# A change to a kernel

A Trainium2 kernel in Tile. Each change is traced through the code before it is run; then its result is given, and at the end why.

## The inputs

From the reference program:

~~~python
D_MODEL = 1024
BATCH = 1
SEQ = 1024
DEPTH = 1
DEC_BATCH = 8
DEC_SEQ = 8
PAST_LEN = 8192
PAGE_SIZE = 128
SSD_EXPAND = 2
SSD_WIDTH = SSD_EXPAND * D_MODEL
SSD_HEAD_DIM = 64
SSD_HEADS = SSD_WIDTH // SSD_HEAD_DIM
SSD_GROUPS = 8
SSD_HEADS_PER_GROUP = SSD_HEADS // SSD_GROUPS
SSD_STATE = 128
SSD_CONV = 4
SSD_CHUNK = 128
SSD_CONV_DIM = SSD_WIDTH + 2 * SSD_GROUPS * SSD_STATE
S5_WIDTH = D_MODEL
S5_GROUP_SIZE = 16
S5_GROUPS = S5_WIDTH // S5_GROUP_SIZE
S5_STATE = 64
DT_MIN = 0.001
DT_MAX = 0.1
NORM_EPS = 1e-6
PROJ_SIZES = (SSD_WIDTH, SSD_CONV_DIM, SSD_HEADS, S5_WIDTH, S5_WIDTH, D_MODEL, D_MODEL)
PROJ_DIM = sum(PROJ_SIZES)
kernel_name = 'hybrid_ssd_s5_gated_decode_step'
_first_inputs = setup_inputs
_narrow_inputs = setup_inputs
~~~

The reference program's inputs, by name, type and shape:

~~~text
x_prompt: float32 [1, 1024, 1024]
x_sample: float32 [8, 8, 1024]
state_conv: float32 [1, 8, 3, 4096]
state_ssm: float32 [1, 8, 32, 64, 128]
state_s5_re: float32 [1, 8, 64, 64]
state_s5_im: float32 [1, 8, 64, 64]
norm_w: float32 [1, 1024]
w_in: float32 [1, 1024, 10272]
conv_w: float32 [1, 4, 4096]
conv_b: float32 [1, 4096]
dt_bias: float32 [1, 32]
A_log: float32 [1, 32]
D_ssd: float32 [1, 32]
ssd_norm_w: float32 [1, 2048]
w_down_ssd: float32 [1, 2048, 1024]
lam_re: float32 [1, 64, 64]
lam_im: float32 [1, 64, 64]
log_dt: float32 [1, 64]
B_re: float32 [1, 64, 64, 16]
B_im: float32 [1, 64, 64, 16]
C_re: float32 [1, 64, 16, 64]
C_im: float32 [1, 64, 16, 64]
D_s5: float32 [1, 1024]
w_glu: float32 [1, 1024, 1024]
b_glu: float32 [1, 1024]
w_down_s5: float32 [1, 1024, 1024]
w_out: float32 [1, 1024, 1024]
final_norm_w: float32 [1024]
~~~

## The kernel

This version passes the check below. Parts that the changes do not touch are left out, as marked.

~~~python
import math
from contextlib import ExitStack
from itertools import chain
import numpy as np
import concourse.bacc as bacc
import concourse.bass as bass
import concourse.tile as tile
from concourse import mybir
from concourse.bass_utils import run_bass_kernel_spmd
F32 = mybir.dt.float32
F32R = mybir.dt.float32r
I32 = mybir.dt.int32
AF = mybir.ActivationFunctionType
ALU = mybir.AluOpType
MUL, ADD, SUB, MAX, MIN = ALU.mult, ALU.add, ALU.subtract, ALU.max, ALU.min
P = 128
TOK = 1088
BLOCKS = ((0, 512), (512, 288), (800, 288))
HALF, QTR = 544, 272
RAW, SQ = 4, 5
RATE_S5 = 1.57
BEFORE = (0, 0, 0, 0, 0, 0, 1, 1, 1, 1, 1, 1, 1, 1, 1, 1, 1, 1)
BESIDE = (2, 1, 1, 1, 2, 1, 1, 2, 1, 1, 3, 1, 2, 1, 1, 0, 2, 1)
AFTER = (2, 1, 2, 2, 1, 2, 2, 1, 2, 2, 1, 2, 3, 0, 0)
WARM = 8
EPS = 1e-6
NOSYNC = mybir.DependencyInfo(mybir.DependencyClass.NoSync, mybir.DependencyReason.DATA)
NEG = -1e30
STORES = {2: ((0, 2), (2, 4), (4, 6), (6, 8)), 5: ((0, 1), (5, 6), (1, 3), (6, 7), (3, 5), (7, 8))}
W_GLU, W_DS5, W_DSSD, W_OUT = 80, 88, 96, 112
C_ID, C_TRI, C_NEG, C_STRI, C_SNEG, C_SBLK, C_EYE, C_ONE, C_R4, C_S3, C_S4 = 0, 128, 256, 384, 448, 512, 576, 592, 720, 724, 728
NCONST = 760
K_NW, K_CW, K_CB, K_SNW, K_BG, K_DS, K_D5, K_DTB, K_AL, K_FW = 0, 8, 136, 168, 184, 192, 208, 216, 248, 280
NPACK = 288
class Ordered:
    def __init__(self, tc, engine):
        self.tc, self.engine, self.last, self.filler = tc, engine, None, None
        self.every, self.count = 1, 0
    def __getattr__(self, name):
        f = getattr(self.engine, name)
        def call(*args, **kw):
            ins = f(*args, **kw).ins
            if self.last is not None:
                self.tc.add_manual_dep(ins, self.last.name, NOSYNC, reason="order")
            self.last = ins
            self.count += 1
            if self.filler and self.count % self.every == 0:
                filler, self.filler = self.filler, None
                next(filler, None)
                self.filler = filler
        return call
class Kernel:
    def __init__(self, ctx, tc, a):
        self.ctx, self.tc, self.a, self.nc = ctx, tc, a, tc.nc
        self.n = 0
        self.pe = Ordered(tc, tc.nc.tensor)
        self.sync0 = Ordered(tc, tc.nc.sync)
        self.side = []
        self.credit = 0.0
        self.sums = self.s0 = None
    def pool(self, name, side=None, **kw):
        p = self.tc.tile_pool(name=name, bufs=1, side=side, reuse_waits="tile", **kw)
        return p
    def name(self, s):
        self.n += 1
        return f"{s}_{self.n}"
    def t(self, pool, shape, tag, bufs=1, dt=F32):
        return pool.tile(shape, dt, tag=tag, bufs=bufs, name=self.name(tag))
    def mm(self, *args, **kw):
        self.pe.matmul(*args, **kw)
    def tr(self, *args):
        self.pe.transpose(*args)
    def psum(self, tag):
        bufs = {"d": 3, "t": 2, "y": 2, "s": 1}[tag]
        return self.pp.tile([P, 512], F32, tag=tag, bufs=bufs, name=self.name("ps" + tag))
# ... lines 76 to 78 left out
        V.tensor_scalar(y.bitcast(I32), v.bitcast(I32), 1, None, op0=ALU.logical_shift_right)
# ... lines 80 to 84 left out
        for _ in range(3):
# ... lines 86 to 91 left out
    def rsqrt(self, pool, v, shape, tag, V=None):
        for y in self.rsqrt_steps(pool, v, shape, tag, V or self.nc.vector):
            pass
        return y
    def weights(self, idx, sync=None, S=None, V=None, cut=0):
        nc = self.nc
        raw = self.t(self.wp, [P, 8, P], "raw", 2)
        hi = self.t(self.wp, [P, 8, P], "whi", 2, F32R)
        lo = self.t(self.wp, [P, 8, P], "wlo", 2, F32R)
        (sync or nc.sync).dma_start(raw, self.a["wt"][idx])
        if S is None:
            for part in (slice(0, cut), slice(cut, 8)) if cut else (slice(0, 8),):
                self.split([x[:, part] for x in (hi, lo, raw)], nc.scalar, nc.vector)
        return hi, lo, raw
    @staticmethod
    def split(w, S, V):
        hi, lo, raw = w
        S.copy(hi, raw)
        V.tensor_tensor(lo, raw, hi.bitcast(F32), op=SUB)
    def dense(self, idx, xh, xl, evac, blocks=BLOCKS, w=None, mid=None):
        wh, wl, _ = w or self.weights(idx)
        n = 8
        for bi, (b0, nb) in enumerate(blocks):
            ps = self.psum("d")
            for k in range(n):
                if mid and k == 4:
                    mid()
                for j, (l, m) in enumerate(((wh, xh), (wl, xh), (wh, xl))):
                    self.mm(ps[:, :nb], l[:, k], m[k][:, b0:b0 + nb],
                            start=k == 0 and j == 0, stop=k == n - 1 and j == 2)
            evac(bi, b0, nb, ps[:, :nb])
            yield nb * len(blocks) / TOK if len(blocks) > 1 else 1
    def drive(self, main, rate=0.0):
        for part in main:
            self.credit += next(rate, 1) if hasattr(rate, "__next__") else rate * (part or 1)
            while self.credit >= 1:
                self.credit -= 1
                self.stage()
    def stage(self):
        while self.side:
            try:
                next(self.side[0])
                return True
            except StopIteration:
                self.side.pop(0)
        return False
    def flush(self):
        while self.stage():
            pass
        self.credit = 0.0
    def cmul_steps(self, E, tmp, shape, ore, oim, ar, ai, br, bi, tag="cm"):
        for o, x, y, op in ((ore, br, bi, SUB), (oim, bi, br, ADD)):
            t1 = self.t(tmp, shape, tag + "1")
            t2 = self.t(tmp, shape, tag + "2")
            E.tensor_tensor(t1, ar, x, op=MUL)
            yield
            E.tensor_tensor(t2, ai, y, op=MUL)
            yield
            E.tensor_tensor(o, t1, t2, op=op)
            yield
    def cmul(self, *args, **kw):
        for _ in self.cmul_steps(*args, **kw):
            pass
    def setup(self):
# ... lines 156 to 158 left out
        self.sg = ctx.enter_context(self.pool("stage", side="left"))
        self.pp = ctx.enter_context(self.pool("psum", space=bass.MemoryType.PSUM))
        self.dp = ctx.enter_context(self.tc.tile_pool(name="dram", bufs=1, space=bass.MemoryType.DRAM))
        self.cn = self.t(self.cp, [P, NCONST], "cn")
# ... lines 163 to 169 left out
        for nm, sh in (("cs", [32, TOK]), ("yz", [16, P, TOK]), ("ssq", [8, TOK]), ("rs", [8, TOK]),
                       ("dt", [P, TOK]), ("sz5", [8, P, TOK]), ("ta", [8, P, TOK]), ("tb", [8, P, TOK]), ("mb", [8, P, TOK])):
            self.d[nm] = [self.dp.tile(sh[1:], F32, tag=f"{nm}{i}", name=f"d_{nm}{i}") for i in range(sh[0])] \
                if len(sh) == 3 else self.dp.tile(sh, F32, tag=nm, name=f"d_{nm}")
    def zt(self):
        return self.t(self.sg, [P, 512], "zt", 3)
    def norm_in(self, tiles, dst, V, params):
        nc, a, pk = self.nc, self.a, self.pk
        S, G = Ordered(self.tc, nc.scalar), Ordered(self.tc, nc.gpsimd)
        sync = self.sync0
        self.hh = [self.t(self.hp, [P, TOK], f"hh{k}", dt=F32R) for k in range(8)]
        self.hl = [self.t(self.hp, [P, TOK], f"hl{k}", dt=F32R) for k in range(8)]
        ws, bank, raw = {}, {}, {}
        W = HALF // 4
        nw = lambda k: pk[:, K_NW + k:K_NW + k + 1]
        sl = lambda h: slice(HALF * h, HALF * h + HALF)
        part = lambda h, b: slice(HALF * h + QTR * b, HALF * h + QTR * b + QTR)
        def weight(j, cuts=(0, 8)):
            ws[j] = [self.t(self.wp, [P, 8, P], tag, 2, dt) for tag, dt in (("whi", F32R), ("wlo", F32R), ("raw", F32))]
            for k in zip(cuts, cuts[1:]):
                sync.dma_start(ws[j][2][:, slice(*k)], a["wt"][tiles[j]][:, slice(*k)])
                yield
        def weight_split(j, k0, k1):
            wh, wl, wr = (x[:, k0:k1] for x in ws[j])
            S.copy(wh, wr)
            V.tensor_tensor(wl, wr, wh.bitcast(F32), op=SUB)
        def product(j, h, k):
            wh, wl, _ = ws[j]
            for b in range(2):
                if k == 0:
                    bank[j, h, b] = self.psum("tdyddtyd"[4 * h + 2 * (j % 2) + b])
                for i, (l, m) in enumerate(((wh, self.hh), (wl, self.hh), (wh, self.hl))):
                    self.mm(bank[j, h, b][:, :QTR], l[:, k], m[k][:, part(h, b)], start=k + i == 0, stop=k == 7 and i == 2)
        def pair(j, h, lag):
            for k in range(8 + lag):
                if k < 8:
                    product(j, h, k)
                if k >= lag:
                    product(j + 1, h, k - lag)
                for jj, kk in ((j, k), (j + 1, k - lag)):
                    if kk == 7:
                        for b in range(2):
                            ps = bank[jj, h, b][:, :QTR]
                            if jj < RAW:
                                raw[jj, h, b] = self.t(p0, [P, QTR], "z", 12)
                                S.copy(raw[jj, h, b], ps)
                            else:
                                self.silu_evac(dst[jj], HALF * h + QTR * b, ps)
                yield
        def some(g, n):
            for _ in range(n):
                next(g, None)
        with ExitStack() as st:
            p0 = st.enter_context(self.pool("p0", side="left"))
            wu = self.t(p0, [P, P], "wu")
            G.memset(wu, 0.0)
            on = self.t(p0, [P, 32], "on")
            S.activation(on, wu[:, :32], AF.Copy, bias=1.0)
            acc = [self.psum("s"), None]
            for _ in range(WARM):
                self.mm(acc[0][:, :P], wu, wu, start=True, stop=True)
            xr, sq, half = {}, {}, {}
            rsb = self.t(p0, [P, TOK], "rsb")
            total = [self.t(p0, [P, HALF], "total", 2) for _ in range(2)]
            def load(h, k):
                xr[h, k] = self.t(p0, [P, HALF], "x", 16)
                sync.dma_start(xr[h, k], a["xt"][:, k, sl(h)])
            def split_hi(k, h):
                S.activation(self.hh[k][:, sl(h)], xr[h, k], AF.Copy, scale=nw(k))
            def split_lo(k, h):
                V.scalar_tensor_tensor(self.hl[k][:, sl(h)], xr[h, k], nw(k), self.hh[k][:, sl(h)].bitcast(F32), op0=MUL, op1=SUB)
            def square(k, h, E, into=None):
                t = sq[h, k] = self.t(p0, [P, HALF], "sq", SQ) if k or into is None else into
                if E is S:
                    S.activation(t, xr[h, k], AF.Square)
                else:
                    E.tensor_tensor(t, xr[h, k], xr[h, k], op=MUL)
                if k and into is not None:
                    G.tensor_tensor(into, into, t, op=ADD)
            def add(h, t, first, last):
                if first:
                    acc[h] = acc[h] or self.psum("s")
                for j in range(4):
                    self.mm(acc[h][32 * j:32 * j + 32, :W], on, t[:, W * j:W * j + W], start=first, stop=last)
            def norms(h):
                v = self.t(p0, [P, W], "v")
                V.tensor_scalar(v, acc[h][:, :W], 1.0 / 1024, EPS, op0=MUL, op1=ADD)
                rs = self.rsqrt(p0, v, [P, W], "r", V)
                half[h] = self.t(p0, [P, 4, W], "sq", SQ)
                V.tensor_tensor(half[h], rs.unsqueeze(1).to_broadcast([P, 4, W]),
                                self.cn[:, C_R4:C_R4 + 4].unsqueeze(2).to_broadcast([P, 4, W]), op=MUL)
            def spread(h, b):
                ps = self.psum("s")
                self.mm(ps[:, :QTR], self.ones, half[h][:, 2 * b:2 * b + 2].rearrange("p j w -> p (j w)"), start=True, stop=True)
                S.copy(rsb[:, part(h, b)], ps[:, :QTR])
            def steps(h, b, tag):
                ps = self.psum(tag)[:, :QTR]
                for k in range(8):
                    j = k % 4
                    self.mm(ps[32 * j:32 * j + 32], wd[:, k], xr[h, k][:, QTR * b:QTR * b + QTR], start=k < 4, stop=k > 3)
                o = self.zt()[:, :QTR]
                V.tensor_tensor(o, ps, rsb[:, part(h, b)], op=MUL)
                sync.dma_start(self.d["dt"][:, part(h, b)], o)
            def gates(h, js):
                todo = []
                for j in js:
                    for b in range(2):
                        z, th = raw[j, h, b], self.zt()[:, :QTR]
                        G.tensor_tensor(z, z, rsb[:, part(h, b)], op=MUL)
                        S.activation(th, z, AF.Tanh, scale=0.5)
                        todo.append((z, th, dst[j][:, part(h, b)]))
                        if len(todo) > 1:
                            gate(*todo.pop(0))
                        yield
                gate(*todo.pop())
            def gate(z, th, out):
                V.scalar_tensor_tensor(z, th, 1.0, z, op0=ADD, op1=MUL)
                sync.dma_start(out, z)
            def finish(h):
                def scale(k):
                    (G if h and k in (1, 3, 5, 6, 7) else V).tensor_tensor(xr[h, k], xr[h, k], rsb[:, sl(h)], op=MUL)
                scale(0)
                scale(1)
                for k in range(8):
                    if k < 6:
                        scale(k + 2)
                    split_hi(k, h)
                    split_lo(k, h)
                    yield
            w0 = weight(0, (0, 2, 8))
            sync.dma_start(pk[:, :8], a["pk"][:, :8])
            load(0, 0)
            next(w0)
            load(0, 1)
            next(w0)
            for k in range(2, 8):
                if k == 3:
                    some(weight(1), 1)
                load(0, k)
            sync.dma_start(self.cn, a["cn"])
            sync.dma_start(pk[:, 8:], a["pk"][:, 8:])
            for k in range(8):
                load(1, k)
            wd = self.t(p0, [P, 8, 32], "wd")
            sync.dma_start(wd, a["wdt"])
            split_hi(0, 0)
            weight_split(0, 0, 2)
            split_lo(0, 0)
            split_hi(1, 0)
            split_lo(1, 0)
            weight_split(0, 2, 8)
            for k in range(2, 8):
                if k == 4:
                    S.copy(ws[1][0], ws[1][2])
                split_hi(k, 0)
                split_lo(k, 0)
                if k == 4:
                    V.tensor_tensor(ws[1][1], ws[1][2], ws[1][0].bitcast(F32), op=SUB)
            for k in range(8):
                square(k, 0, S if k in (3, 5, 7) else G, total[0])
            for k in range(8):
                split_hi(k, 1)
                split_lo(k, 1)
            for k in range(4):
                square(k, 1, G, total[1])
            G.tensor_tensor(wd, wd, pk[:, K_NW:K_NW + 8].unsqueeze(2).to_broadcast([P, 8, 32]), op=MUL)
            A = pair(0, 0, 4)
            some(A, 18)
            some(weight(2), 1)
            some(weight(3), 1)
            A = pair(0, 1, 2)
            for k in range(10):
                some(A, 1)
                if k == 2:
                    add(0, total[0], True, True)
                    next(params)
                    V.filler = params
                    norms(0)
                if k in (7, 8):
                    spread(0, k - 7)
                if k == 7:
                    for kk in range(4, 8):
                        square(kk, 1, S if kk % 2 else G)
                    weight_split(2, 0, 2)
                    weight_split(2, 2, 8)
            some(A, 9)
            weight_split(3, 0, 2)
            weight_split(3, 2, 8)
            steps(0, 0, "d")
            A = pair(2, 0, 4)
            gt = gates(0, (0, 1))
            for k in range(12):
                some(A, 1)
                if k == 1:
                    add(1, total[1], True, False)
                    for kk in range(4, 8):
                        add(1, sq[1, kk], False, kk == 7)
                    norms(1)
                some(gt, 1)
                if k in (7, 8):
                    spread(1, k - 7)
                if k == 10:
                    steps(0, 1, "d")
            some(A, 9)
            V.every = 8
            fA = finish(0)
            gt = chain(gates(1, (0, 1)), gates(0, (2, 3)), gates(1, (2, 3)))
            A = pair(2, 1, 4)
            some(weight(4), 1)
            some(weight(5), 1)
            for k in range(12):
                some(A, 1)
                if k in (3, 8):
                    steps(1, k == 8, "s")
                if k == 7:
                    weight_split(4, 0, 2)
                    weight_split(4, 2, 8)
                some(fA, 1)
                some(gt, k < 5)
            some(A, 9)
            weight_split(5, 0, 2)
            weight_split(5, 2, 8)
            V.every = 1
            for _ in finish(1):
                pass
            V.every = 99
            some(gt, 99)
        V.filler = None
        yield
        for h in range(2):
            yield from pair(4, h, 4)
    def decays(self, p):
        nc, pk, cn = self.nc, self.pk, self.cn
        V, S = nc.vector, nc.scalar
        W = 288
        keep = lambda nm, w=W: self.t(p, [P, w], nm)
        self.dt, self.ncs, self.dec = keep("dt"), keep("ncs"), keep("dec")
        self.etot, self.etots = keep("etot", 256), keep("etots", 256)
        dts = self.t(p, [P, 1115], "xc", 8)
        b1, b2 = (self.t(p, [P, TOK], "ysb", 2) for _ in range(2))
        nc.sync.dma_start(dts[:, :TOK], self.d["dt"])
        yield
        ps = self.psum("t")
        for c in range(9):
            n = P if c < 8 else 64
            self.mm(ps[:n, c * 32:(c + 1) * 32], dts[:, c * P:c * P + n], self.cn[:, C_S4:C_S4 + 32], start=True, stop=True)
        dt = self.dt
        bc = lambda c0: pk[:, c0:c0 + 32].unsqueeze(1).to_broadcast([P, 9, 32])
        v3 = lambda x: x.rearrange("p (c h) -> p c h", h=32)
        v, e, s = (b1[:, W * j:W * j + W] for j in range(3))
        s2, q, da = (b2[:, W * j:W * j + W] for j in range(3))
        nc.gpsimd.memset(v[64:, 256:], 0.0)
        V.tensor_tensor(v3(v)[:, :8], v3(ps[:, :W])[:, :8], bc(K_DTB)[:, :8], op=ADD)
        V.tensor_tensor(v[:64, 256:], ps[:64, 256:W], pk[:64, K_DTB:K_DTB + 32], op=ADD)
        V.scalar_tensor_tensor(e, v, -1.0, v, op0=MUL, op1=MAX)
        S.activation(e, e, AF.Exp, scale=-1.0)
        V.tensor_scalar(s, e, 2.0, None, op0=ADD)
        V.reciprocal(s, s)
        V.tensor_tensor(s, s, e, op=MUL)
        V.tensor_tensor(s2, s, s, op=MUL)
        V.tensor_scalar(q, s2, 1.0 / 17, None, op0=MUL)
        for k in (15, 13, 11, 9, 7, 5, 3):
            V.scalar_tensor_tensor(q, q, 1.0 / k, s2, op0=ADD, op1=MUL)
        V.scalar_tensor_tensor(q, q, 1.0, s, op0=ADD, op1=MUL)
        V.tensor_scalar(v, v, 0.0, None, op0=MAX)
        V.scalar_tensor_tensor(dt, q, 2.0, v, op0=MUL, op1=ADD)
        ea = self.t(p, [P, 256], "xdt", 2)[:, :32]
        S.activation(ea, pk[:, K_AL:K_AL + 32], AF.Exp)
# ... lines 438 to 441 left out
        for _ in range(7):
            yield
        row = self.t(p, [32, 1115], "xc", 8)[:, :TOK]
        for c0 in (0, 4):
            ps = self.psum("y")
            for c in range(4):
                cc = c0 + c
                self.mm(ps[:32, c * P:(c + 1) * P], da[:, cc * 32:(cc + 1) * 32], self.tri, start=True, stop=True)
            V.tensor_copy(row[:, c0 * P:c0 * P + 512], ps[:32])
        ps = self.psum("s")
        self.mm(ps[:32, :64], da[:64, 256:], cn[:64, C_STRI:C_STRI + 64], start=True, stop=True)
        V.tensor_copy(row[:, 1024:], ps[:32, :64])
        nc.sync.dma_start(self.d["cs"], row)
        ps = self.psum("t")
        for b in range(2):
            for j in range(4):
                self.mm(ps[32 * j:32 * j + 32, 32 * b:32 * b + 32], cn[:64, C_STRI + 32 * b:C_STRI + 32 * b + 32], da[:64, 256:],
                        start=True, stop=True)
        self.esm = pk[:, K_DTB:K_DTB + 64].rearrange("p (b h) -> p b h", h=32)
        S.activation(pk[:, K_DTB:K_DTB + 64], ps[:, :64], AF.Exp)
        yield
        cs = self.psum("t")
        self.mm(cs[:, :256], self.tri, da[:, :256], start=True, stop=True)
        V.tensor_scalar(self.ncs[:, :256], cs[:, :256], -1.0, None, op0=MUL)
        css = self.psum("t")
        self.mm(css[:64, :32], cn[:64, C_STRI:C_STRI + 64], da[:64, 256:], start=True, stop=True)
        V.tensor_scalar(self.ncs[:64, 256:], css[:64, :32], -1.0, None, op0=MUL)
        tot = self.psum("y")
        self.mm(tot[:, :256], self.ones, da[:, :256], start=True, stop=True)
        S.activation(self.etot, tot[:, :256], AF.Exp)
        V.tensor_tensor(self.dec[:, :256], tot[:, :256], self.ncs[:, :256], op=ADD)
        tots = self.psum("y")
        self.mm(tots[:64, :32], cn[:64, C_SBLK:C_SBLK + 64], da[:64, 256:], start=True, stop=True)
        V.tensor_tensor(self.dec[:64, 256:], tots[:64, :32], self.ncs[:64, 256:], op=ADD)
        S.activation(self.dec[:, :256], self.dec[:, :256], AF.Exp)
        S.activation(self.dec[:64, 256:], self.dec[:64, 256:], AF.Exp)
        ts = self.psum("s")
        self.mm(ts[:, :256], self.ones[:64], dab.rearrange("p b h -> p (b h)"), start=True, stop=True)
        S.activation(self.etots, ts[:, :256], AF.Exp)
        yield
    def conv_tile(self, p, idx, mt, out):
        nc = self.nc
        V, S, G = nc.vector, nc.scalar, nc.gpsimd
# ... lines 485 to 488 left out
        def evac(bi, b0, nb, ps):
            if bi < 2:
                S.copy(xp[:, 3 + b0:3 + b0 + nb], ps)
            else:
                S.copy(xp[:, 3 + b0:1027], ps[:, :224])
                S.copy(sv[:, :, 3:11], ps[:, 224:].rearrange("p (b t) -> p b t", t=8))
                G.tensor_copy(self.cso[:, mt, 0], xp[:, 1024:1027])
                G.tensor_copy(self.cso[:, mt, 1:9], sv[:, :, 8:11])
                xc = self.t(p, [P, 1115], "xc", 8)
                cw = lambda j: self.cwh[:, mt * 4 + j:mt * 4 + j + 1]
                W = 1112
# ... lines 500 to 506 left out
    def gate_tile(self, p, idx, out):
        nc = self.nc
        sz = self.t(p, [P, TOK], "sz", 3)
        out.append(sz)
        def evac(bi, b0, nb, ps):
            th = self.zt()
            nc.scalar.activation(th[:, :nb], ps, AF.Tanh, scale=0.5)
            nc.vector.scalar_tensor_tensor(sz[:, b0:b0 + nb], th[:, :nb], 1.0, ps, op0=ADD, op1=MUL)
        yield from self.dense(idx, self.hh, self.hl, evac)
    def silu_evac(self, dst, b0, ps, sync=None):
        nc, nb = self.nc, ps.shape[1]
        th = self.zt()
        nc.scalar.activation(th[:, :nb], ps, AF.Tanh, scale=0.5)
        nc.vector.scalar_tensor_tensor(th[:, :nb], th[:, :nb], 1.0, ps, op0=ADD, op1=MUL)
        (sync or nc.sync).dma_start(dst[:, b0:b0 + nb], th[:, :nb])
    def silu_out(self, idx, dst, cut=0):
        w = self.weights(idx, cut=cut)
        yield from self.dense(idx, self.hh, self.hl, lambda bi, b0, nb, ps: self.silu_evac(dst, b0, ps), w=w)
    def tanh_out(self, idx, dst):
        nc = self.nc
        def evac(bi, b0, nb, ps):
            th = self.zt()
            nc.scalar.activation(th[:, :nb], ps, AF.Tanh, scale=0.5)
            nc.sync.dma_start(dst[:, b0:b0 + nb], th[:, :nb])
        yield from self.dense(idx, self.hh, self.hl, evac)
    def ssd(self, p, g, xcs, szs):
        nc, a = self.nc, self.a
        V, S, G = nc.vector, nc.scalar, nc.gpsimd
        x0, x1, Bc, Cc = xcs
        def load(g):
            s0 = self.t(p, [P, 8, 256], "s0")
            nc.sync.dma_start(s0, a["s0"][g])
            return s0
        ys = [self.t(p, [P, TOK], "ysb", 2) for _ in range(2)]
        h4 = lambda x: x.rearrange("p (h q) -> p h q", h=4)
        s0 = self.s0 or load(g)
        state = [None]
        chunk = {}
        def prepare(c):
            smp = c == 8
            L = 64 if smp else P
# ... lines 548 to 551 left out
            if smp:
                xs = []
                for src in (x0, x1, Bc, Cc):
# ... lines 555 to 557 left out
                    xs.append(d)
            else:
                xs = [s[:, cl] for s in (x0, x1, Bc, Cc)]
            pt = self.psum("t")
            for j in range(3):
                self.tr(pt[:L, j * P:(j + 1) * P], xs[j], self.ident)
            self.mm(pt[:L, 384:384 + L], xs[2], xs[3], start=True, stop=True)
            m = self.t(p, [P, 4, L], "msk", 2)
            ng = self.cn[:64, C_SNEG:C_SNEG + 64] if smp else self.neg
            V.tensor_tensor(m[:L], ea[:L], ng.unsqueeze(1).to_broadcast([L, 4, L]), op=ADD)
            for h in range(4):
                S.activation(m[:L, h], m[:L, h], AF.Exp, bias=self.ncs[:L, hc + h:hc + h + 1])
            bt = None if smp else (self.t(p, [P, P], "b3", 2, F32R), self.t(p, [P, P], "bt", 2, F32R))
            if not smp:
                S.copy(bt[0], pt[:, 256:384])
                V.tensor_tensor(bt[1], pt[:, 256:384], bt[0].bitcast(F32), op=SUB)
            xdt = self.t(p, [P, 256], "xdt", 2)
# ... lines 575 to 578 left out
            if 0 < c < 8:
                S.activation(ea, ea, AF.Exp)
                G.tensor_tensor(ea, ea, xs[3].unsqueeze(1).to_broadcast([P, 4, L]), op=MUL)
            if not smp:
                xh, xl = self.t(p, [P, 256], "x3", 2, F32R), self.t(p, [P, 256], "xl", 2, F32R)
                S.copy(xh, xd)
                G.tensor_tensor(xl, xd, xh.bitcast(F32), op=SUB)
                xd = xh, xl
            bx = smp and [stack(h, pt[:, 256:384], xd) for h in range(2)]
            chunk[c] = (L, hc, cl, xs, ea, m, bt, xdt, xd, bx)
        def stack(h, bs, xd):
            own, other, last = (slice(32 * q, 32 * q + 32) for q in (h, 1 - h, 2))
            b3, x3 = self.t(p, [P, P], "b3", 2, F32R)[:96], self.t(p, [P, 256], "x3", 2, F32R)[:96]
            S.copy(b3[own], bs[own])
            S.copy(b3[last], bs[own])
            V.tensor_tensor(b3[other], bs[own], b3[own].bitcast(F32), op=SUB)
            S.copy(x3[own], xd[own])
            S.copy(x3[other], xd[own])
            V.tensor_tensor(x3[last], xd[own], x3[own].bitcast(F32), op=SUB)
            bx = self.t(p, [96, 4, P], "bx", 2, F32R)
            V.tensor_tensor(bx, b3.bitcast(F32).unsqueeze(1).to_broadcast([96, 4, P]),
                            self.cn[:96, C_S3:C_S3 + 4].unsqueeze(2).to_broadcast([96, 4, P]), op=MUL)
            return bx, x3
        def earlier():
            C = chunk[8][3][3]
            ps = self.psum("s")
            for b in range(8):
                self.mm(ps[32 * (b % 4):32 * (b % 4) + 32, 256 * (b // 4):256 * (b // 4) + 256],
                        C[:, 32 * (b // 4):32 * (b // 4) + 32], s0[:, b], start=True, stop=True)
            past = self.t(p, [P, 2, 4, 64], "bca", 2)
            V.tensor_tensor(past, ps.rearrange("p (b h q) -> p b h q", b=2, h=4),
# ... lines 610 to 614 left out
        def outputs(c, past=None):
            L, hc, cl, xs, ea, m, bt, xdt, xd, bx = chunk[c]
            smp = c == 8
            for q in range(2):
                yp = self.psum("y")
                two = [(2 * q + hh, yp[64 * hh:64 * hh + 64, :L]) for hh in range(2)]
                hs = lambda h: slice(64 * h, 64 * h + 64)
                for h, o in two:
                    self.mm(o, xdt[:L, hs(h)], m[:L, h], start=True, stop=c == 0)
                if smp:
                    for b in range(2):
                        for h, o in two:
                            self.mm(o[:, 32 * b:32 * b + 32], past[:, b, h],
                                    self.cn[:, :160].rearrange("p (j c) -> p j c", c=40)[:, :, :8], start=False, stop=b == 1)
                elif c > 0:
                    for h, o in two:
                        self.mm(o, state[0][:, hs(h)], ea[:, h], start=False, stop=True)
                V.scalar_tensor_tensor(ys[q][:, cl], xs[q], self.pk[:, K_DS + 2 * g + q:K_DS + 2 * g + q + 1], yp[:, :L], op0=MUL, op1=ADD)
            if not smp:
                sp = self.psum("s")
                for j, (l, m_) in enumerate(((bt[0], xd[0]), (bt[1], xd[0]), (bt[0], xd[1]))):
                    self.mm(sp[:, :256], l, m_, start=j == 0, stop=j == 2)
                new = self.t(p, [P, 256], "st", 2)
                if c == 0:
                    V.tensor_copy(new, sp[:, :256])
                else:
                    V.tensor_tensor(h4(new), h4(state[0]), self.etot[:, hc:hc + 4].unsqueeze(2).to_broadcast([P, 4, 64]), op=MUL)
                    V.tensor_tensor(new, new, sp[:, :256], op=ADD)
# ... lines 643 to 646 left out
        def round_(r):
            bx, x3 = chunk[8][-1][r]
            for tag, b in ((("s", 0), ("t", 2)), (("y", 0), ("y", 2)))[r]:
                sp = self.psum(tag)
                for j in range(2):
                    self.mm(sp[:, 256 * j:256 * j + 256], bx[:, b + j], x3, start=True, stop=True)
                sv = s0[:, 4 * r + b:4 * r + b + 2].rearrange("p b q -> p (b q)")
                V.tensor_tensor(sv, sv, sp, op=ADD)
# ... lines 655 to 666 left out
        nc.sync.dma_start(a["ssm_s"][g], s0)
        self.s0 = load(g + 1) if g < 7 else None
        prepare(0)
        yield
# ... lines 671 to 676 left out
        for q in range(2):
            V.scalar_tensor_tensor(ys[q], ys[q], 0.5, szs[q], op0=MUL, op1=MUL)
            nc.sync.dma_start(self.d["yz"][2 * g + q], ys[q])
            S.activation(xcs[q][:, :TOK], ys[q], AF.Square)
        n = 1 if g < 7 else 2
        if n == 1:
            G.tensor_tensor(xcs[0][:, :TOK], xcs[0][:, :TOK], xcs[1][:, :TOK], op=ADD)
        def sums():
            ps = self.psum("s")
            for j in range(4):
                for q in range(n):
                    self.mm(ps[32 * j:32 * j + 32, :272], self.ones[:, :32], xcs[q][:, 272 * j:272 * j + 272], start=q == 0, stop=q == n - 1)
            r = self.zt()[:, :272]
            S.copy(r, ps[:, :272])
            for j in range(4):
                nc.sync.dma_start(self.d["ssq"][g:g + 1, 272 * j:272 * j + 272], r[32 * j:32 * j + 1])
        self.sums = sums
    def s5_params(self, p, px, V):
        nc, a = self.nc, self.a
        G = nc.gpsimd
# ... lines 697 to 741 left out
        yield
        step, _ = yield from exp(x, 32, "ex1", False)
        ar = tm("ar")
        V.tensor_tensor(ar[:, :32], lr, step, op=MUL)
# ... lines 746 to 750 left out
        yield
        mag, magm1 = yield from exp(ar, 64, "ex2", True)
        two_pi = 2 * np.pi
        c1 = 6.28125
        c2 = float(np.float32(np.floor((two_pi - c1) * 2 ** 22) / 2 ** 22))
        c3 = float(np.float32(two_pi - c1 - c2))
        def reduce(x):
            n = tm("rn", 32)
            V.tensor_scalar(n, x, 1.0 / two_pi, 12582912.0, op0=MUL, op1=ADD)
            yield
            V.tensor_scalar(n, n, 12582912.0, None, op0=SUB)
            yield
            for c in (c1, c2, c3):
                V.scalar_tensor_tensor(x, n, -c, x, op0=MUL, op1=ADD)
                yield
# ... lines 766 to 770 left out
        V.tensor_scalar(h, ang, 0.5, None, op0=MUL)
        yield
        V.tensor_tensor(h2, h, h, op=MUL)
# ... lines 774 to 779 left out
        V.scalar_tensor_tensor(sn, sn, 1.0, h, op0=ADD, op1=MUL)
# ... lines 781 to 787 left out
        V.scalar_tensor_tensor(sin, cs, 1.0, sn, op0=ADD, op1=MUL)
        yield
        V.tensor_scalar(sin, sin, 2.0, None, op0=MUL)
# ... lines 791 to 793 left out
        V.tensor_scalar(cos, cm1, 1.0, None, op0=ADD)
        yield
        a_re, a_im = tm("a_re"), tm("a_im")
        V.tensor_tensor(a_re, mag, cos, op=MUL)
        yield
        V.tensor_tensor(a_im, mag, sin, op=MUL)
# ... lines 800 to 806 left out
        V.tensor_tensor(den, lr, lr, op=MUL)
        yield
        V.tensor_tensor(t2, li, li, op=MUL)
        yield
        V.tensor_tensor(den, den, t2, op=ADD)
# ... lines 812 to 863 left out
    def u_tile(self, p, i):
        nc = self.nc
        S = nc.scalar
        ub = self.t(p, [P, 8, 136], "ub", 1)
        def evac(bi, b0, nb, ps):
            npr = min(nb, 1024 - b0)
            S.copy(ub[:, :, 8 + b0 // 8:8 + (b0 + npr) // 8], ps[:, :npr].rearrange("p (c j) -> p j c", j=8))
            if npr < nb:
                S.copy(ub[:, :, 0:8], ps[:, npr:].rearrange("p (c j) -> p j c", j=8))
                nc.sync.dma_start(self.ud[i].rearrange("(j k) g c -> (k g) j c", j=8), ub)
        yield from self.dense(48 + i, self.hh, self.hl, evac)
    def s5(self, p):
        nc, a = self.nc, self.a
        V, S, G = nc.vector, nc.scalar, nc.gpsimd
        B = [dict() for _ in range(9)]
        def kernels(i):
# ... lines 880 to 882 left out
            gd = self.dp.tile([P, 240], F32, tag=f"gd{i}", name=f"d_gd{i}")
# ... lines 884 to 886 left out
            CA = self.t(p, [P, 2, 4, 9, 16], "CA", 3)
# ... lines 888 to 904 left out
            yield
            kp = self.psum("t")
            for q in range(4):
                for r in range(2):
# ... lines 909 to 915 left out
            for r in range(2):
                ps = self.psum(("t", "s")[r])
                for q in range(4):
                    self.tr(ps[:, q * P:(q + 1) * P], Bs[:, r, q].rearrange("p j k -> p (j k)"), self.ident)
                S.copy(bT[:, r].rearrange("p q m -> p (q m)"), ps)
            yield
            Tp = b["Tp"] = self.t(p, [P, 8, P], "Tp", 2)
            for j in range(8):
                nc.sync.dma_start(Tp[16 * j:16 * j + 16], gd.rearrange("(g k) c -> k g c", g=8)[:, :, 112 - 16 * j:240 - 16 * j])
        def inputs(i):
            b = B[i]
            ps4 = slice(4 * i, 4 * i + 4)
            U = b["U"] = self.t(p, [P, 8, 136], "U", 2)
# ... lines 929 to 937 left out
            for q2 in range(2):
                for r in range(2):
                    ps = self.psum("yt"[q2])
                    for qq in range(2):
                        q = 2 * q2 + qq
                        for e in range(2):
                            self.mm(ps[64 * e:64 * e + 64, 136 * qq:136 * qq + 136], b["bT"][:, r, q, 64 * e:64 * e + 64],
                                    U[:, 2 * q + e], start=True, stop=True)
                    S.copy(bs[:, r, 2 * q2:2 * q2 + 2].rearrange("p q c -> p (q c)"), ps[:, :272])
                yield
            br = self.t(p, [P, 2, 4, P], "br")
# ... lines 949 to 972 left out
        def outputs(i):
# ... lines 974 to 976 left out
            for q in range(4):
                ps = [self.psum("yt"[q % 2]) for _ in range(2)]
                for e in range(2):
                    self.mm(ps[e][:, :136], Tp[:, 2 * q + e], U[:, 2 * q + e], start=True, stop=False)
                for r in range(2):
                    for e in range(2):
                        rs = slice(64 * e, 64 * e + 64)
                        self.mm(ps[e][:, :136], CAf[rs, r, q, 16:], Sb[rs, r, q, :136], start=False, stop=r == 1)
                for e in range(2):
                    S.copy(yb[:, 2 * q + e], ps[e][:, :136])
                yield
            nc.sync.dma_start(self.yd[i], yb)
        def run(g, n=99):
            for _, _ in zip(range(n), g):
                yield
        ker = [kernels(i) for i in range(8)]
        next(ker[0])
        yield
        yield from run(ker[0])
        for i in range(9):
            if i < 8:
                inp = inputs(i)
                next(inp)
                if i < 7:
                    next(ker[i + 1])
                yield
                yield from run(inp, 2)
# ... lines 1004 to 1011 left out
    def gelu_tile(self, p, i):
        nc = self.nc
        V, S = nc.vector, nc.scalar
        yl = self.t(p, [P, 8, 136], "yl", 2)
        nc.sync.dma_start(yl, self.yd[i].rearrange("(i k) g c -> (k g) i c", i=8))
        yg = self.t(p, [P, TOK], "yg", 2)
        S.activation(yg[:, :1024].rearrange("p (c j) -> p j c", j=8), yl[:, :, 8:], AF.Gelu_apprx_tanh)
        S.activation(yg[:, 1024:].rearrange("p (c j) -> p j c", j=8), yl[:, :, :8], AF.Gelu_apprx_tanh)
        S.copy(self.yh[i], yg)
        V.tensor_tensor(self.yl[i], yg, self.yh[i].bitcast(F32), op=SUB)
    def glu(self, p, gh, gl):
        nc, pk = self.nc, self.pk
        V, S, G = nc.vector, nc.scalar, nc.gpsimd
        bh = self.t(p, [P, 8], "bh")
        V.tensor_scalar(bh, pk[:, K_BG:K_BG + 8], 0.5, None, op0=MUL)
        for m in range(8):
# ... lines 1028 to 1032 left out
            def evac(bi, b0, nb, ps):
                sl = slice(b0, b0 + nb)
                t = self.zt()[:, :nb]
                S.activation(t, ps, AF.Tanh, scale=0.5, bias=bh[:, m:m + 1])
                V.scalar_tensor_tensor(t, t, 1.0, sz[:, sl], op0=ADD, op1=MUL)
                S.activation(gh[m][:, sl], t, AF.Copy, scale=0.25)
                V.scalar_tensor_tensor(gl[m][:, sl], t, 0.25, gh[m][:, sl].bitcast(F32), op0=MUL, op1=SUB)
            yield from self.dense(W_GLU + m, self.yh, self.yl, evac)
    def down_s5(self, gh, gl):
        nc = self.nc
        for m in range(8):
            def evac(bi, b0, nb, ps):
                sl = slice(b0, b0 + nb)
                tb = self.zt()[:, :nb]
                nc.sync.dma_start(tb, self.d["tb"][m][:, sl])
                nc.vector.scalar_tensor_tensor(tb, tb, 1.0, ps, op0=ADD, op1=MUL)
                nc.sync.dma_start(self.d["mb"][m][:, sl], tb)
            yield from self.dense(W_DS5 + m, gh, gl, evac)
    def group_norms(self, p):
        nc = self.nc
        V = nc.vector
        v = self.t(p, [P, 68], "gv")
        flat = lambda d: d.rearrange("g t -> (g t)").rearrange("(p c) -> p c", c=68)
        nc.sync.dma_start(v, flat(self.d["ssq"]))
        V.tensor_scalar(v, v, 1.0 / 256, EPS, op0=MUL, op1=ADD)
        r = self.rsqrt(p, v, [P, 68], "gn")
        nc.sync.dma_start(flat(self.d["rs"]), r)
    def yn_block(self, p, t0, hs, ls):
        nc = self.nc
        V, S = nc.vector, nc.scalar
# ... lines 1063 to 1075 left out
    def down_ssd(self, p, t0, yn, mh, ml):
        nc = self.nc
        V, S = nc.vector, nc.scalar
# ... lines 1079 to 1097 left out
    def out_proj(self, p, t0, mh, ml, last):
        nc, a = self.nc, self.a
        V, S, G = nc.vector, nc.scalar, nc.gpsimd
# ... lines 1101 to 1103 left out
        acc, rp = [None, None], {}
        total = [self.t(p, [P, QTR], "fs", 2) for _ in range(2)]
        W = QTR // 4
        todo = []
        sync = Ordered(self.tc, nc.sync)
        if last:
            V, S = Ordered(self.tc, V), Ordered(self.tc, S)
        def add(q, sqs):
            acc[q] = self.psum("y")
            for sq in sqs:
                for j in range(4):
                    self.mm(acc[q][32 * j:32 * j + 32, :W], self.ones[:, :32], sq[:, W * j:W * j + W],
                            start=sq is sqs[0], stop=sq is sqs[-1])
        def norm(q):
            v = self.t(p, [P, W], "fv", 2)
            V.tensor_scalar(v, acc[q][:, :W], 1.0 / 1024, EPS, op0=MUL, op1=ADD)
            for rs in self.rsqrt_steps(p, v, [P, W], "fr", V):
                yield
            ex[q] = self.t(p, [P, 4, W], "fx", 2)
            V.tensor_tensor(ex[q], rs.unsqueeze(1).to_broadcast([P, 4, W]),
                            self.cn[:, C_R4:C_R4 + 4].unsqueeze(2).to_broadcast([P, 4, W]), op=MUL)
        def spread(q):
            rp[q] = self.psum("t")
            self.mm(rp[q][:, :QTR], self.ones, ex[q].rearrange("p j w -> p (j w)"), start=True, stop=True)
# ... lines 1128 to 1142 left out
        ws, ex, first = {}, {}, []
# ... lines 1144 to 1162 left out
            def mid():
                add(*todo.pop())
                first.append(norm(0))
                for _ in zip(range(5), first[0]):
                    pass
            yield from self.dense(None, mh, ml, evac, blocks=((QTR * q, QTR),), w=ws[m], mid=mid if last and (m, q) == (6, 1) else None)
        def end():
            if last:
                spread(0)
                result(0, 2)
            add(*todo.pop())
            for q in (1,) if last else (0, 1):
                for _ in norm(q):
                    pass
                yield
                spread(q)
                result(q, 5)
        self.ending = end()
    def build(self):
# ... lines 1182 to 1185 left out
        self.ud = [self.dp.tile([P, 8, 136], F32, tag=f"ud{i}", name=f"d_ud{i}") for i in range(8)]
        self.yd = [self.dp.tile([P, 8, 136], F32, tag=f"yd{i}", name=f"d_yd{i}") for i in range(8)]
        p = left.enter_context(self.pool("s5", side="left"))
        V = Ordered(self.tc, nc.vector)
# ... lines 1190 to 1198 left out
        py = left.enter_context(self.pool("s5y", side="left"))
# ... lines 1200 to 1281 left out
    same = j[:, None] // 8 == j[None, :] // 8
# ... lines 1283 to 1292 left out
_PERM = (np.arange(8)[:, None, None] * 128 + np.arange(8)[None, None, :] * 16 + np.arange(16)[None, :, None]).reshape(-1)
def _tiles(w):
    K, M = w.shape
    return w.reshape(K // P, P, M // P, P).transpose(2, 1, 0, 3)
def _pairs(v):
    r = v.reshape((32, 2) + v.shape[1:])
    return np.ascontiguousarray(r.transpose((1, 2, 0) + tuple(range(3, r.ndim))).reshape((P, 32) + v.shape[2:]))
# ... lines 1300 to 1339 left out
_OUTS = {"y": (P, 8, TOK), "conv": (P, 32, 9, 3), "ssm_p": (8, P, 256), "ssm_s": (8, P, 8, 256), "s5o": (P, 2, 32, 9)}
def host_out(r):
    y = np.asarray(r["y"]).transpose(2, 1, 0).reshape(TOK, 1024)
    cv = np.asarray(r["conv"]).transpose(2, 3, 1, 0).reshape(9, 3, 4096)
    sp = np.asarray(r["ssm_p"]).transpose(0, 2, 1).reshape(1, 1, 32, 64, P)
    ss = np.asarray(r["ssm_s"]).transpose(2, 0, 3, 1).reshape(1, 8, 32, 64, P)
    s5 = np.asarray(r["s5o"]).reshape(2, 64, 2, 32, 9).transpose(2, 4, 3, 0, 1).reshape(2, 9, 64, 64)
    c = np.ascontiguousarray
    return (c(y[:1024].reshape(1, 1024, 1024)), c(y[1024:].reshape(8, 8, 1024)), c(cv[:1][None]), c(sp),
            c(s5[0, 8:][None]), c(s5[1, 8:][None]), c(cv[1:][None]), c(ss), c(s5[0, :8][None]), c(s5[1, :8][None]))
def build(tc, nc, a, **kw):
    with ExitStack() as ctx:
        Kernel(ctx, tc, a).build(**kw)
def kernel(**inputs):
    arrays = {k: np.ascontiguousarray(v) for k, v in host_in(**inputs).items()}
    nc = bacc.Bacc("TRN2", target_bir_lowering=False, num_devices=1)
    a = {k: nc.dram_tensor(k, v.shape, mybir.dt.from_np(v.dtype), kind="ExternalInput").ap() for k, v in arrays.items()}
    for k, s in _OUTS.items():
        a[k] = nc.dram_tensor(k, s, F32, kind="ExternalOutput").ap()
    with tile.TileContext(nc) as tc:
        build(tc, nc, a)
    r = run_bass_kernel_spmd(nc, [arrays], core_ids=[0])
    return host_out(r.results[0])
~~~

## The check

Each version is built for the chip and then run in the instruction-level simulator with its race detector on. The run must end, and the outputs must be finite and agree with the reference within bounds. A version can fail by a data race, a semaphore race, a deadlock, NaN or inf, wrong values, a read of memory that it has not written, or a refusal by the build. The simulator fills memory that was never written with NaN and refuses most reads of bytes that still belong to an earlier tile. Tile gives a tile its slot at its first write; tiles of one tag take their slots in the order in which the code first writes them, while other ready work may be reordered; a deadlock over slots is found when the kernel is built.

## Change 1, to the kernel above

~~~diff
--- before.py
+++ after.py
@@ -17,7 +17,7 @@
 TOK = 1088
 BLOCKS = ((0, 512), (512, 288), (800, 288))
 HALF, QTR = 544, 272
-RAW, SQ = 4, 5
+RAW, SQ = 4, 7
 RATE_S5 = 1.57
 BEFORE = (0, 0, 0, 0, 0, 0, 1, 1, 1, 1, 1, 1, 1, 1, 1, 1, 1, 1)
 BESIDE = (2, 1, 1, 1, 2, 1, 1, 2, 1, 1, 3, 1, 2, 1, 1, 0, 2, 1)
@@ -212,7 +212,10 @@
                             ps = bank[jj, h, b][:, :QTR]
                             if jj < RAW:
                                 raw[jj, h, b] = self.t(p0, [P, QTR], "z", 12)
-                                S.copy(raw[jj, h, b], ps)
+                                if jj < 2:
+                                    S.copy(raw[jj, h, b], ps)
+                                else:
+                                    V.tensor_tensor(raw[jj, h, b], ps, rsb[:, part(h, b)], op=MUL)
                             else:
                                 self.silu_evac(dst[jj], HALF * h + QTR * b, ps)
                 yield
@@ -230,7 +233,6 @@
                 self.mm(acc[0][:, :P], wu, wu, start=True, stop=True)
             xr, sq, half = {}, {}, {}
             rsb = self.t(p0, [P, TOK], "rsb")
-            total = [self.t(p0, [P, HALF], "total", 2) for _ in range(2)]
             def load(h, k):
                 xr[h, k] = self.t(p0, [P, HALF], "x", 16)
                 sync.dma_start(xr[h, k], a["xt"][:, k, sl(h)])
@@ -238,19 +240,14 @@
                 S.activation(self.hh[k][:, sl(h)], xr[h, k], AF.Copy, scale=nw(k))
             def split_lo(k, h):
                 V.scalar_tensor_tensor(self.hl[k][:, sl(h)], xr[h, k], nw(k), self.hh[k][:, sl(h)].bitcast(F32), op0=MUL, op1=SUB)
-            def square(k, h, E, into=None):
-                t = sq[h, k] = self.t(p0, [P, HALF], "sq", SQ) if k or into is None else into
-                if E is S:
-                    S.activation(t, xr[h, k], AF.Square)
-                else:
-                    E.tensor_tensor(t, xr[h, k], xr[h, k], op=MUL)
-                if k and into is not None:
-                    G.tensor_tensor(into, into, t, op=ADD)
-            def add(h, t, first, last):
-                if first:
-                    acc[h] = acc[h] or self.psum("s")
-                for j in range(4):
-                    self.mm(acc[h][32 * j:32 * j + 32, :W], on, t[:, W * j:W * j + W], start=first, stop=last)
+            def square(k, h):
+                sq[h, k] = self.t(p0, [P, HALF], "sq", SQ)
+                S.activation(sq[h, k], xr[h, k], AF.Square)
+            def add(h, ks):
+                acc[h] = acc[h] or self.psum("s")
+                for k in ks:
+                    for j in range(4):
+                        self.mm(acc[h][32 * j:32 * j + 32, :W], on, sq[h, k][:, W * j:W * j + W], start=k == 0, stop=k == 7)
             def norms(h):
                 v = self.t(p0, [P, W], "v")
                 V.tensor_scalar(v, acc[h][:, :W], 1.0 / 1024, EPS, op0=MUL, op1=ADD)
@@ -275,7 +272,8 @@
                 for j in js:
                     for b in range(2):
                         z, th = raw[j, h, b], self.zt()[:, :QTR]
-                        G.tensor_tensor(z, z, rsb[:, part(h, b)], op=MUL)
+                        if j < 2:
+                            V.tensor_tensor(z, z, rsb[:, part(h, b)], op=MUL)
                         S.activation(th, z, AF.Tanh, scale=0.5)
                         todo.append((z, th, dst[j][:, part(h, b)]))
                         if len(todo) > 1:
@@ -287,7 +285,7 @@
                 sync.dma_start(out, z)
             def finish(h):
                 def scale(k):
-                    (G if h and k in (1, 3, 5, 6, 7) else V).tensor_tensor(xr[h, k], xr[h, k], rsb[:, sl(h)], op=MUL)
+                    V.tensor_tensor(xr[h, k], xr[h, k], rsb[:, sl(h)], op=MUL)
                 scale(0)
                 scale(1)
                 for k in range(8):
@@ -325,51 +323,53 @@
                 split_lo(k, 0)
                 if k == 4:
                     V.tensor_tensor(ws[1][1], ws[1][2], ws[1][0].bitcast(F32), op=SUB)
-            for k in range(8):
-                square(k, 0, S if k in (3, 5, 7) else G, total[0])
+                if k > 4:
+                    square(k - 5, 0)
             for k in range(8):
                 split_hi(k, 1)
                 split_lo(k, 1)
-            for k in range(4):
-                square(k, 1, G, total[1])
+                if k < 5:
+                    square(k + 3, 0)
             G.tensor_tensor(wd, wd, pk[:, K_NW:K_NW + 8].unsqueeze(2).to_broadcast([P, 8, 32]), op=MUL)
             A = pair(0, 0, 4)
-            some(A, 18)
+            some(A, 10)
+            add(0, range(4))
+            some(A, 2)
+            add(0, range(4, 8))
+            some(A, 9)
+            norms(0)
             some(weight(2), 1)
             some(weight(3), 1)
-            A = pair(0, 1, 2)
-            for k in range(10):
+            A = pair(0, 1, 4)
+            for k in range(6):
+                square(k, 1)
+            for k in range(12):
                 some(A, 1)
-                if k == 2:
-                    add(0, total[0], True, True)
-                    next(params)
-                    V.filler = params
-                    norms(0)
-                if k in (7, 8):
-                    spread(0, k - 7)
+                if k in (6, 7):
+                    spread(0, k - 6)
                 if k == 7:
-                    for kk in range(4, 8):
-                        square(kk, 1, S if kk % 2 else G)
+                    square(6, 1)
                     weight_split(2, 0, 2)
                     weight_split(2, 2, 8)
+                if k == 8:
+                    square(7, 1)
+                if k in (8, 10):
+                    add(1, range(2 * k - 16, 2 * k - 12))
             some(A, 9)
             weight_split(3, 0, 2)
             weight_split(3, 2, 8)
-            steps(0, 0, "d")
+            next(params)
+            V.filler = params
+            norms(1)
             A = pair(2, 0, 4)
             gt = gates(0, (0, 1))
             for k in range(12):
                 some(A, 1)
-                if k == 1:
-                    add(1, total[1], True, False)
-                    for kk in range(4, 8):
-                        add(1, sq[1, kk], False, kk == 7)
-                    norms(1)
-                some(gt, 1)
-                if k in (7, 8):
-                    spread(1, k - 7)
-                if k == 10:
-                    steps(0, 1, "d")
+                if k in (3, 5):
+                    steps(0, k == 5, "d")
+                if k in (8, 9):
+                    spread(1, k - 8)
+                some(gt, k < 5)
             some(A, 9)
             V.every = 8
             fA = finish(0)
@@ -389,7 +389,6 @@
             some(A, 9)
             weight_split(5, 0, 2)
             weight_split(5, 2, 8)
-            V.every = 1
             for _ in finish(1):
                 pass
             V.every = 99
~~~

### Trace

1. Hunks in order.
 - `SQ` goes from 5 to 7 slots of `[P, 544]` fp32.
 - `pair` evacuates `jj` 2 and 3 by VectorE, as `ps * rsb[:, part(h, b)]`, into tag "z".
 - The two `total` tiles go.
 - `square` is ScalarE only, and `add(h, ks)` accumulates squares into `acc[h]` (PSUM tag "s").
 - `gates` multiplies only for `j < 2`, on VectorE. `finish` scales on VectorE only.
 - Half-0 squares are interleaved with the splits. `add(0, ...)` and `norms(0)` move into or after `pair(0, 0, 4)`.
 - `pair(0, 1)` gets lag 4. Half-1 squares, `spread(0, ·)` and `add(1, ...)` sit around it. `params` now starts before `norms(1)`.
 - `steps(0, ·, "d")` moves to k 3 and 5 of `pair(2, 0)`, `spread(1, ·)` to k 8 and 9, and `gt` advances while `k < 5`.
 - `V.every = 1` before `finish(1)` goes.

2. Space and names. `total` held 2·544·4 = 4352 bytes per partition, and two more "sq" slots add 2·2176 = 4352. The net is zero. No use of `total[0]`, the old `square` arguments or the old `add` arguments survives in `norm_in`. `rsb` is a local of `norm_in`, so `pair` sees it by closure; it is bound before `pair` first runs. `pair(4, h, 4)` has `jj >= RAW` and does not touch it.

3. Does the new evacuation read `rsb` before it is written? `pair(2, 0)` evacuates at k=7 and k=11 and reads `part(0, b)`. The writer is `S.copy(rsb[:, part(h, b)], ...)` in `spread(0, 0)` and `spread(0, 1)`, at k=6 and 7 of `pair(0, 1)`. `pair(2, 1)` reads `part(1, b)`, written at k=8 and 9 of `pair(2, 0)`. Both writes come earlier in program order, so each read has its tracked dependency. Operands are `[P, 272]` each, with one PSUM input and an SBUF output. The Trainium skill's PSUM page permits VectorE one PSUM tensor input, so the operand is legal.

4. Is any product scaled twice or not at all? `j` 0 and 1 are copied raw and multiplied in `gates`; `j` 2 and 3 are multiplied at evacuation and skipped in `gates`. Each is scaled once, and `gate` is unchanged.

5. "sq" slots, half 0. The loop at k=5,6,7 writes squares 0,1,2, and the next loop at k=0..4 writes squares 3..7. That is eight tiles for seven slots: `sq[0, 7]` needs `sq[0, 0]` released. Its release is the matmul in `add(0, range(4))`, issued later than the square. Could ScalarE and TensorE wait on each other? `some(A, 10)` runs k=0..9: `product(0, 0, 0..7)` and `product(1, 0, 0..5)`. These need `hh`/`hl` half 0 and weights 0 and 1; all those ScalarE and VectorE instructions precede `square(7, 0)` in their chains. Banks are t, d, y, d, all free. `add(0, range(4))` reads squares 0..3, also earlier. TensorE therefore arrives without square 7, and the slot opens. `add(0, range(4, 8))` follows after k=10 and 11.

6. Accumulation of `acc[0]`. It is the warm-up "s" tile. At k=0, four matmuls with start=True write quadrants 0..3; k=1..7 have start=False. Products in between go to other banks, whose start flags clear only their own bank. The warm-up covered 128 columns and `W` is 136, but k=0 clears each quadrant's bits and overwrites all 136. The sum is correct.

7. "sq" slots, half 1. `norms(0)` writes `half[0]`, then squares 0..5 of half 1 are written: seven live. All half-0 squares are freed by `add(0, ...)`. `square(6, 1)` at k=7 comes after `spread(0, 1)`, the last reader of `half[0]`. `square(7, 1)` at k=8 needs `sq[1, 0]`, released by `add(1, range(0, 4))`, issued right after it. Does that `add` depend on ScalarE work behind square 7? It needs squares 0..3 (earlier) and bank "s". That bank is held by `spread(0, 1)`, whose `S.copy` is ahead of `square(6, 1)`. The k=8 product needs only `ws[1]` and half-1 splits. TensorE passes, so no cycle forms. k=10 gives `range(4, 8)`, so all eight squares are added, with stop at 7.

8. ScalarE in front of square 7: `weight_split(2, ...)` at k=7 writes "whi" slots of `ws[0]`. Their last reader is `product(0, 1, 7)`, issued in the same trip. The raw DMA reuses the slot freed by the split of weight 0. This also completes.

9. "s", one slot: acc0, spread 00, spread 01, acc1, spread 10, spread 11, steps(1,0), steps(1,1). `acc[1]` is read by the first instruction of `norms(1)`, before k=8 of `pair(2, 0)` needs the bank. Printed pair tags never use "s". Each tile's reader precedes the next tile's writer.

10. "d", three slots, in `pair(2, 0)`: j=2 takes one at k=0, `steps(0, 0)` at k=3, j=3 at k=4, `steps(0, 1)` at k=5. The fourth needs the k=3 tile, freed by VectorE's `V.tensor_tensor(o, ps, rsb...)`. That needs a "zt" slot. The order of "zt" is th0, th1, th2, o, th3, o2. th0 is freed by the gate at k=1, th1 at k=2, th2 at k=3. So o reuses th0, th3 reuses th1, and o2 reuses th2. None waits for a later matmul.

11. "z", 12 slots: eight from `pair(0, ·)`, four from `pair(2, 0)`. Four more in `pair(2, 1)` need `gates(0, (0, 1))` finished. `some(gt, k < 5)` gives five advances: four yields and the final `gate`. All four are released. The chained `gt` then advances five times in `pair(2, 1)`, the fifth using `raw[2, 0, 0]`, already evacuated.

12. Inputs changed in place. `finish(0)` scales `xr[0, k]` only after both `steps(0, ·)` and all half-0 squares; `steps(1, ·)` at k=3 and 8 of `pair(2, 1)` precede `finish(1)`. `norms(1)` writes `half[1]` after the adds, and `spread(1, ·)` reads it after that. `wd` is scaled on GpSimd before any `steps`.

13. `params`. `next(params)` then the filler on V has its old form, placed before `norms(1)`. Fewer advances fall inside `norm_in`. Does the rest still run? Part of `s5_params` and the lines of `build` that finish it are left out. The printed code already drops to every 99th instruction and then `V.filler = None`, which suggests a remainder is drained elsewhere. This is the one open dependence.

14. Weighing. The riskiest new access is the eighth square on a seven-slot tag, twice. It is closed by `add(0, range(4))` and by `add(1, range(2 * k - 16, 2 * k - 12))` at k=8, each reachable by TensorE without that square. The early `rsb` reads close on `spread`. No printed line yields a fault; the forecast is a pass, with doubt left for the unseen draining of `params`.

Verdict before the run: it passes the check (chance of passing: 84 in 100).

### Result

The version passed the check. It also gave the right result on a Trainium2 chip.

## Why change 1 passed

A near version deadlocked:

~~~text
DeadlockException: Deadlock detected!
Tile pss_85_545 (needed by I-546, InstMatmult from kernel.py::42) is waiting for a slot of tag 's' of pool 'psum' (bufs=1); all of that tag's slots are held by pss_84_516.
If the tiles on a line above must be live at the same time, raise bufs= for their tag or give some of them another tag.
  line 1355, in kernel: with tile.TileContext(nc) as tc:
~~~

From that version to this one:

~~~diff
--- before.py
+++ after.py
@@ -342,5 +342,5 @@
             some(weight(3), 1)
             A = pair(0, 1, 4)
-            for k in range(8):
+            for k in range(6):
                 square(k, 1)
             for k in range(12):
@@ -349,8 +349,11 @@
                     spread(0, k - 6)
                 if k == 7:
+                    square(6, 1)
                     weight_split(2, 0, 2)
                     weight_split(2, 2, 8)
-                if k in (5, 9):
-                    add(1, range(k - 5, k - 1))
+                if k == 8:
+                    square(7, 1)
+                if k in (8, 10):
+                    add(1, range(2 * k - 16, 2 * k - 12))
             some(A, 9)
             weight_split(3, 0, 2)
~~~

The single "s" bank is where this could most easily have broken. In `pair(0, 1, 4)` both `spread(0, ·)` and `acc[1]` take tag "s" (`"s": 1`), and every matmul goes through the ordered `self.pe`. The line `if k in (8, 10):` opens `acc[1]` only after `spread(0, k - 6)` at k = 6 and 7. Each spread tile is released by its own `S.copy`, and `acc[1]` by the first instruction of `norms(1)`, before `spread(1, 0)`.

The near version had `if k in (5, 9):`. There `acc[1]` took the bank at k = 5, `spread(0, 0)` asked for it at k = 6, and the matmuls that complete `acc[1]` came at k = 9, behind the blocked one on the same ordered queue. The message names tag 's', bufs=1, held by `pss_84_516` (likely `acc[1]`) and wanted by `pss_85_545` (likely `spread(0, 0)`).

Moving the squares avoids a second cycle, which the later adds would otherwise open (not run by itself). `half[0]` plus six squares fill `SQ = 7`. With the adds at k = 8 and 10, a seventh square ahead of the spreads would find no free slot before `spread(0, 1)` has read `half[0]`, while the `S.copy` that frees "s" for `spread(0, 1)` would stand behind that square. The slot rule comes from the code and the message. The chip result is reported separately from the simulator pass.

The trace in hindsight. Step 9 decided it, by listing the "s" tiles in order with `acc[1]` after both half-0 spreads; step 7 closed the "sq" side at k = 7 and 8. Step 14 ranked the "sq" slots as riskiest, while the near run met tag 's' first; both were closed. Step 13 rested on left-out lines of `s5_params` and `build`; the result settles that the remaining `params` work is done somewhere.

To carry over. When an accumulator and short-lived tiles share a one-slot PSUM tag on an ordered TensorE queue, check that no other tile of the tag is requested between the accumulator's first matmul and its last read. When squares are hoisted, count the tag's live tiles and see what stands behind the one that must wait.
